# Vector-engine schedule of the attention output projection: residual adds, weight splits and deferred low halves of the normed activations

A Trainium2 kernel in raw Bass, reviewed for correctness before it was run.

## The reference

~~~python
import jax, jax.numpy as jnp
from jax import lax
import numpy as np
D_MODEL = 2048
BATCH = 1
SEQ = 256
DEPTH = 2
N_MIXERS = 2
EPS = 1e-6
CHUNK = 128
GMLP_WIDTH = D_MODEL
GMLP_GROUP = 128
GMLP_GROUPS = GMLP_WIDTH // GMLP_GROUP
HEAD_DIM = 128
HEADS_PER_GROUP = D_MODEL // 256
DILATION_CONFIGS = ((128, 1), (512, 4), (2048, 16))
N_DIL = len(DILATION_CONFIGS)
ATTN_WIDTH = HEADS_PER_GROUP * HEAD_DIM
QKV_WIDTH = 3 * N_DIL * ATTN_WIDTH
ROT_DIM = HEAD_DIM // 4
ROPE_THETA = 500000.0
FFN_DIM = 5632
CONV_WIDTH = 3
kernel_name = "hybrid_gmlp_dilated_attn_convffn"
def rms_norm(x, g):
    xf = x.astype(jnp.float32)
    y = xf * lax.rsqrt(jnp.mean(xf * xf, axis=-1, keepdims=True) + EPS)
    return (y * g.astype(jnp.float32)).astype(x.dtype)
def layer_norm(x, g, b):
    xf = x.astype(jnp.float32)
    mu = jnp.mean(xf, axis=-1, keepdims=True)
    xc = xf - mu
    var = jnp.mean(xc * xc, axis=-1, keepdims=True)
    y = xc * lax.rsqrt(var + EPS) * g.astype(jnp.float32) + b.astype(jnp.float32)
    return y.astype(x.dtype)
def rotary_tables(seq):
    pos = jnp.arange(seq, dtype=jnp.float32)
    inv = jnp.float32(ROPE_THETA) ** (-jnp.arange(0, ROT_DIM, 2, dtype=jnp.float32) / ROT_DIM)
    ang = pos[:, None] * inv[None, :]
    return jnp.cos(ang), jnp.sin(ang)
def apply_partial_rope(t, cos, sin):
    half = ROT_DIM // 2
    c = cos[None, :, None, None, :].astype(t.dtype)
    s = sin[None, :, None, None, :].astype(t.dtype)
    t1 = t[..., :half]
    t2 = t[..., half:ROT_DIM]
    return jnp.concatenate([t1 * c - t2 * s, t1 * s + t2 * c, t[..., ROT_DIM:]], axis=-1)
def gmlp_chunk_mixer(h, w_in, ln_g, ln_b, w_s, b_s, w_out):
    B, S, _ = h.shape
    z = jax.nn.gelu(h @ w_in)
    u, v = jnp.split(z, 2, axis=-1)
    v = layer_norm(v, ln_g, ln_b)
    vc = v.reshape(B, S // CHUNK, CHUNK, GMLP_GROUPS, GMLP_GROUP)
    causal = jnp.tril(jnp.ones((CHUNK, CHUNK), dtype=bool))
    ws = jnp.where(causal[None], w_s, 0).astype(v.dtype)
    mixed = jnp.einsum('gts,bnsgc->bntgc', ws, vc) + b_s.T[None, None, :, :, None].astype(v.dtype)
    return (u * mixed.reshape(B, S, GMLP_WIDTH)) @ w_out
def dilated_group_attention(q, k, v, window, dilation):
    B, S, H, E = q.shape
    d = dilation
    wb = window // dilation
    L = S // d
    nb = -(-L // wb)
    Lp = nb * wb
    pad_end = ((0, 0), (0, Lp - L), (0, 0), (0, 0), (0, 0))
    pad_front = ((0, 0), (wb, 0), (0, 0), (0, 0), (0, 0))
    def strided(t):
        return jnp.pad(t.reshape(B, L, d, H, E), pad_end)
    def context(t):
        tp = jnp.pad(t, pad_front).reshape(B, nb + 1, wb, d, H, E)
        return jnp.concatenate([tp[:, :-1], tp[:, 1:]], axis=2)
    qb = strided(q).reshape(B, nb, wb, d, H, E)
    kc = context(strided(k))
    vc = context(strided(v))
    s = jnp.einsum('bnqrhe,bnkrhe->bnrhqk', qb, kc).astype(jnp.float32) * (HEAD_DIM ** -0.5)
    qi = jnp.arange(wb)[:, None]
    kj = jnp.arange(2 * wb)[None, :]
    dist = wb + qi - kj
    band = (dist >= 0) & (dist <= wb)
    key_sub = jnp.arange(nb)[:, None] * wb - wb + jnp.arange(2 * wb)[None, :]
    mask = band[None] & (key_sub >= 0)[:, None, :]
    s = jnp.where(mask[None, :, None, None], s, -jnp.inf)
    m = jnp.max(s, axis=-1, keepdims=True)
    p = jnp.exp(s - m)
    den = jnp.sum(p, axis=-1, keepdims=True)
    lse = (m + jnp.log(den))[..., 0]
    o = jnp.einsum('bnrhqk,bnkrhe->bnqrhe', p / den, vc.astype(jnp.float32))
    o = o.reshape(B, Lp, d, H, E)[:, :L].reshape(B, S, H, E)
    lse = jnp.transpose(lse, (0, 1, 4, 2, 3)).reshape(B, Lp, d, H)[:, :L].reshape(B, S, H)
    return o, lse
def dilated_attention_mixer(h, w_qkv, w_o, cos, sin):
    B, S, _ = h.shape
    qkv = (h @ w_qkv).reshape(B, S, 3, N_DIL, HEADS_PER_GROUP, HEAD_DIM)
    q = apply_partial_rope(qkv[:, :, 0], cos, sin)
    k = apply_partial_rope(qkv[:, :, 1], cos, sin)
    v = qkv[:, :, 2]
    outs, lses = [], []
    for g, (window, dilation) in enumerate(DILATION_CONFIGS):
        o_g, l_g = dilated_group_attention(q[:, :, g], k[:, :, g], v[:, :, g], window, dilation)
        outs.append(o_g)
        lses.append(l_g)
    wts = jax.nn.softmax(jnp.stack(lses), axis=0)
    o = jnp.einsum('gbsh,gbshe->bshe', wts, jnp.stack(outs))
    return o.reshape(B, S, ATTN_WIDTH).astype(h.dtype) @ w_o
def conv_ffn(h, w_gate, w_up, conv_w, conv_b, w_down):
    g = h @ w_gate
    g = lax.conv_general_dilated(
        g, conv_w[:, None, :].astype(g.dtype), window_strides=(1,),
        padding=[(CONV_WIDTH - 1, 0)], dimension_numbers=('NWC', 'WIO', 'NWC'),
        feature_group_count=FFN_DIM) + conv_b.astype(g.dtype)
    return (jax.nn.silu(g) * (h @ w_up)) @ w_down
def setup_inputs(seed: int = 0) -> dict:
    key = jax.random.key(seed)
    ks = jax.random.split(key, 24)
    n_a = (DEPTH + 1) // 2
    n_b = DEPTH // 2
    f32 = jnp.float32
    def dense(k, shape, fan_in):
        return jax.random.normal(k, shape, f32) * (fan_in ** -0.5)
    def gain(k, shape):
        return 1.0 + 0.02 * jax.random.normal(k, shape, f32)
    return {
        "x": jax.random.normal(ks[0], (BATCH, SEQ, D_MODEL), f32),
        "a_ln": gain(ks[1], (n_a, D_MODEL)),
        "a_w_in": dense(ks[2], (n_a, D_MODEL, 2 * GMLP_WIDTH), D_MODEL),
        "a_sgu_ln_g": gain(ks[3], (n_a, GMLP_WIDTH)),
        "a_sgu_ln_b": 0.02 * jax.random.normal(ks[4], (n_a, GMLP_WIDTH), f32),
        "a_w_s": dense(ks[5], (n_a, GMLP_GROUPS, CHUNK, CHUNK), CHUNK),
        "a_b_s": gain(ks[6], (n_a, GMLP_GROUPS, CHUNK)),
        "a_w_out": dense(ks[7], (n_a, GMLP_WIDTH, D_MODEL), GMLP_WIDTH),
        "b_ln": gain(ks[8], (n_b, D_MODEL)),
        "b_w_qkv": dense(ks[9], (n_b, D_MODEL, QKV_WIDTH), D_MODEL),
        "b_w_o": dense(ks[10], (n_b, ATTN_WIDTH, D_MODEL), ATTN_WIDTH),
        "ffn_ln": gain(ks[11], (DEPTH, D_MODEL)),
        "ffn_w_gate": dense(ks[12], (DEPTH, D_MODEL, FFN_DIM), D_MODEL),
        "ffn_w_up": dense(ks[13], (DEPTH, D_MODEL, FFN_DIM), D_MODEL),
        "ffn_conv_w": dense(ks[14], (DEPTH, CONV_WIDTH, FFN_DIM), CONV_WIDTH),
        "ffn_conv_b": 0.02 * jax.random.normal(ks[15], (DEPTH, FFN_DIM), f32),
        "ffn_w_down": dense(ks[16], (DEPTH, FFN_DIM, D_MODEL), FFN_DIM),
        "final_ln": gain(ks[17], (D_MODEL,)),
    }
def reference(x, a_ln, a_w_in, a_sgu_ln_g, a_sgu_ln_b, a_w_s, a_b_s, a_w_out,
              b_ln, b_w_qkv, b_w_o, ffn_ln, ffn_w_gate, ffn_w_up, ffn_conv_w,
              ffn_conv_b, ffn_w_down, final_ln):
    cos, sin = rotary_tables(x.shape[1])
    h = x
    for i in range(DEPTH):
        j = i // N_MIXERS
        if i % N_MIXERS == 0:
            h = h + gmlp_chunk_mixer(rms_norm(h, a_ln[j]), a_w_in[j], a_sgu_ln_g[j],
                                     a_sgu_ln_b[j], a_w_s[j], a_b_s[j], a_w_out[j])
        else:
            h = h + dilated_attention_mixer(rms_norm(h, b_ln[j]), b_w_qkv[j], b_w_o[j], cos, sin)
        h = h + conv_ffn(rms_norm(h, ffn_ln[i]), ffn_w_gate[i], ffn_w_up[i],
                         ffn_conv_w[i], ffn_conv_b[i], ffn_w_down[i])
    return rms_norm(h, final_ln)
_drawn_inputs = setup_inputs
def setup_inputs(seed=0):
    import zlib
    import numpy as np
    out = dict(_drawn_inputs(seed))
    spreads = {}
    factors = {'a_ln': 3.035,
     'a_sgu_ln_g': 7.091,
     'a_sgu_ln_b': 6.998,
     'a_b_s': 4.583,
     'b_ln': 8.0,
     'ffn_ln': 3.277,
     'ffn_conv_b': 4.669,
     'final_ln': 2.82}
    for name, (base, spread) in spreads.items():
        noise = np.random.default_rng([zlib.crc32(name.encode()), seed]).standard_normal(out[name].shape)
        drawn = base * np.exp(spread * noise) if base else spread * noise
        out[name] = __import__('jax').numpy.asarray(drawn.astype(out[name].dtype))
    for name, factor in factors.items():
        out[name] = (out[name] * factor).astype(out[name].dtype)
    return out
~~~

## The kernel before

This version passed the check below.

Parts that the change does not touch are left out, as marked.

~~~python
from contextlib import ExitStack
import numpy as np
import concourse.bass as bass
from concourse import mybir
F32 = mybir.dt.float32
F32R = mybir.dt.float32r
BF16 = mybir.dt.bfloat16
ACT = mybir.ActivationFunctionType
ALU = mybir.AluOpType
AX_X = mybir.AxisListType.X
P = 128
S = 256
D = 2048
KT = D // P
FFN = 5632
FB = FFN // P
HEADS = 8
GROUPS = 3
E = 128
CHUNK = 128
EPS = 1e-6
ROT = E // 4
HALF = ROT // 2
THETA = 500000.0
DILATIONS = ((128, 1), (512, 4), (2048, 16))
MASKED = -1e30
UT = 8
RING = 4
AHEAD = 2
UC = UT * P
U_V = 0
U_U = U_V + KT * KT // UT
U_AO = U_U + KT * KT // UT
U_F0 = U_AO + KT * KT // UT
U_D0 = U_F0 + 2 * FB * KT // UT
U_QKV = U_D0 + KT * FB // UT
V_TILES = 4
V_BLOCKS = HEADS * GROUPS // V_TILES
V_UNITS = V_TILES * KT // UT
HEAD_UNITS = 2 * GROUPS * KT // UT
U_HEADS = U_QKV + (V_BLOCKS - 1) * V_UNITS
U_VLAST = U_HEADS + HEADS * HEAD_UNITS
U_WO = U_VLAST + V_UNITS
U_F1 = U_WO + KT * HEADS // UT
U_D1 = U_F1 + 2 * FB * KT // UT
UNITS = U_D1 + KT * FB // UT
P_U = 0
P_AO = P_U + KT // 2
P_F0 = P_AO + KT // 2
P_D0 = P_F0 + FB
P_QKV = P_D0 + KT // 2
HEAD_PAIRS = GROUPS
P_WO = P_QKV + HEADS * HEAD_PAIRS
P_F1 = P_WO + KT // 2
P_D1 = P_F1 + FB
X_LOADS = KT // 2
SQUARED_AT = {6: (0, 1), 7: (2,), 8: (3, 4), 9: (5,), 10: (6, 7)}
COLS = 4 * P
BLOCKS = D // COLS
BLOCK_UNITS = KT * 4 // UT
SKEW = 32
LINE = 256
LAST_UNITS = FB * 4 // UT
ENDING = RING
FIRST = 4 * KT // UT
FIRST_KT = UT // 2
DEEP_STAGES = {7: ((0, 0),), 8: ((0, 1),), 9: ((0, 2), (1, 0)), 10: ((0, 3), (1, 1)), 11: ((1, 2), (1, 3))}
C_BLN = 0
C_FLN = KT
C_CONV = 3 * KT
VECS = C_CONV + 2 * 4 * FB
ADDED_F0 = KT // 2
ADDED_QKV = 2 * (KT // 2)
ADDED_F1 = 3 * (KT // 2)
GAINS = {1: C_FLN, 2: C_BLN, 3: C_FLN + KT}
NORM_PAIRS = KT // 2
def pair_of(j):
    return bass.ds(2 * j, 2)
def one(c):
    return bass.ds(c, 1)
def gx_step(j):
    return 19 + 2 * j if j < NORM_PAIRS - 1 else 33
def wait_pos(eng, semaphore, value):
    if not isinstance(value, int) or value > 0:
        eng.wait_ge(semaphore, value)
Q0 = S + (GROUPS - 1) * P
SC = 2 * Q0
def by_parity(ap):
    return ap.rearrange("p (i r) -> p r i", r=2)
def parities(ap):
    return ap.rearrange("p (r i) -> p r i", r=2)
def trunk(nc, w_stream, x_t, gain_d, vecs_d, ln_row, ws_t, bs_row, mask_d, rope_d, fin_row, out):
    with ExitStack() as ctx:
        def sb(name, shape, dt=F32):
            return ctx.enter_context(nc.sbuf_tensor(name, shape, dt))
        def sem(name):
            return ctx.enter_context(nc.semaphore(name))
        row = 2 * S * 4
        sb("lead", [P, (-(-(-nc.sbuf_base // 64) * 64) % row) // 4])
        raw = [sb(f"raw{i}", [P, UC]) for i in range(RING)]
        w_hi = [sb(f"w_hi{i}", [P, UC + LINE // 4], F32R) for i in range(RING)]
        w_lo = [sb(f"w_lo{i}", [P, UC + LINE // 4], F32R) for i in range(RING)]
        h = sb("h", [P, KT, S])
        x_at = nc.sbuf_base + SKEW
        arena_at = x_at + KT * row
        arena_bytes = FB * row + LINE
        sb("moving", [P, (KT + FB) * 2 * S + (SKEW + LINE) // 4])
        X = nc.alloc_sbuf_tensor_at("X", [P, KT, 2 * S], F32R, offset=x_at)
        assert x_at % row == SKEW and arena_at % row == SKEW
        vecs = sb("vecs", [P, VECS])
        gain = sb("gain", [P, KT])
        tok_std = sb("tok_std", [P, 2])
        tok_rinv = sb("tok_rinv", [P, 2])
        v_rows = sb("v_rows", [P, 2, BLOCKS])
        v_sum = sb("v_sum", [P, 2])
        v_shift = sb("v_shift", [P, 2])
        v_squares = sb("v_squares", [P, 2, 2])
        v_var = sb("v_var", [P, 2])
# ... lines 119 to 142 left out
        BLK = S * 4
        V = place("V", 0, [P, 2, D])
        U = place("U", KT * BLK, [P, KT, S])
        GX = place("GX", 2 * KT * BLK, [P, KT, 2 * S], F32R)
        at = 4 * KT * BLK
        WS = place("WS", at, [P, KT, P])
        BS = place("BS", at + 8 * BLK, [P, KT, P])
# ... lines 150 to 154 left out
        OX = place("OX", 0, [P, HEADS, 2 * S], F32R)
        at = HEADS * 2 * BLK
        QK = [place(f"QK{i}", at + i * 6 * BLK, [P, GROUPS, 2, S]) for i in range(2)]
        at += 12 * BLK
        VA = place("VA", at, [P, 2, HEADS * GROUPS * E])
# ... lines 160 to 172 left out
        Z = nc.alloc_sbuf_tensor_at("Z", [P, 2, D], F32, offset=x_at)
        y_junk = nc.alloc_sbuf_tensor_at("y_junk", [P, 2, COLS], F32, offset=x_at + 2 * D * 4)
        fin_gain = nc.alloc_sbuf_tensor_at("fin_gain", [P, D], F32, offset=x_at + 3 * D * 4)
        acc = [ctx.enter_context(nc.psum_tensor(f"acc{i}", [P, 2, 2 * S], F32)) for i in range(2)]
        sc_ps = ctx.enter_context(nc.psum_tensor("sc_ps", [P, 3, 512], F32))
        sc_flat = sc_ps[:, :, :].rearrange("p b c -> p (b c)")
        misc = ctx.enter_context(nc.psum_tensor("misc", [P, 512], F32))
# ... lines 180 to 203 left out
        hcopied = sem("hcopied")
        pair_summed = sem("pair_summed")
        half_added = sem("half_added")
        pair_taken = sem("pair_taken")
# ... lines 208 to 280 left out
        def placed(tiles, slot, u, a=0, b=UC):
            at = SKEW // 4 if u < U_U or U_QKV <= u < U_HEADS or U_VLAST <= u < U_WO else 0
            return tiles[slot][:, at + a:at + b]
        def by_chunk(ap):
# ... lines 285 to 293 left out
        def _(sp):
# ... lines 295 to 306 left out
            sp.dma_start(vecs[:, :], vecs_d).then_inc(vecs_landed, 16)
            with sp.Fori(1, UNITS // RING) as q:
                for slot in range(RING):
                    sp.wait_ge(lo_ready, RING * q + (slot + 1 - RING))
# ... lines 311 to 325 left out
        def _(pool):
# ... lines 327 to 333 left out
            def norm_sums(n, pairs):
                pool.wait_ge(ms_ready, n)
                nc.gpsimd.memset(ssum[:, :], 0.0).then_inc(ss_clear, 1)
                pool.wait_ge(ss_clear, n + 1)
                with pool.Fori(0, pairs) as i:
                    pool.wait_ge(squared, pairs * (n - 1) + 1 + i)
                    pool.wait_ge(ss_added, pairs * n + i)
# ... lines 341 to 371 left out
        def _(act):
            def split_step(first, s, rounds=0):
                c = first + s + AHEAD
                slot, q = c % RING, rounds + c // RING
                act.wait_ge(raw_landed[slot], 16 * q + 16)
                wait_pos(act, units_done, RING * rounds + (c + 1 - RING))
                nc.scalar.activation(placed(w_hi, slot, c), raw[slot][:, :], ACT.Copy).then_inc(hi_ready, 1)
            def settled():
                act.wait_ge(vecs_landed, 16)
            def high_copy(pair, s, done):
                act.wait_ge(units_done, done)
                nc.scalar.activation(hc[:, :, :], acc[s][:, :, 0:S], ACT.Copy).then_inc(hcopied, 1)
            def square_pair(n, pr):
                nc.scalar.activation(sq[:, :, :], h[:, pair_of(pr), :], ACT.Square).then_inc(squared, 1)
            def norm_pair(n, pr):
                wait_pos(act, ss_added, NORM_PAIRS * n + pr)
                settled()
                for b in range(2):
                    to, source = X[:, 2 * pr + b, 0:S], h[:, 2 * pr + b, :]
                    if n == 2:
                        to, source = parities(to), by_parity(source)
                    nc.scalar.activation(to, source, ACT.Copy,
                                         scale=vecs[:, one(GAINS[n] + 2 * pr + b)]).then_inc(x_hi, 1)
                square_pair(n, pr)
            def rms(n):
                act.wait_ge(ms_ready, n + 1)
# ... lines 398 to 404 left out
            def v_square(n):
# ... lines 406 to 408 left out
                nc.scalar.activation(v_junk[:, :], V[:, t, D // 2 * half:D // 2 * (half + 1)], ACT.Square,
                                     bias=v_shift[:, t:t + 1], accum_out=v_squares[:, t, half:half + 1])\
                    .then_inc(v_squared, 1)
            def gelu_evac(pair, pr, stage, s, dst, done):
                if stage == 0:
                    high_copy(pair, s, done)
                if stage == 1:
                    act.wait_ge(pair_taken, pair + 1)
                    settled()
                    nc.scalar.activation(dst[:, pair_of(pr), :], gu[:, :, 2:S + 2], ACT.Gelu_apprx_tanh)\
                        .then_inc(gelued, 1)
            def residual(n, pair, pr):
                act.wait_ge(pair_summed, pair + 1)
                norm_pair(n, pr)
            def down_copy(c):
                act.wait_ge(units_done, U_D0 + LAST_UNITS * (c + 1))
# ... lines 425 to 428 left out
            def h_turn(n):
                act.wait_ge(h_to_turn, n + 1)
                act.wait_ge(x_ready, 4 * KT)
                act.wait_ge(squared, 3 * NORM_PAIRS)
                nc.scalar.activation(h[:, 2 * n:2 * n + 2, :].rearrange("p a b -> p (a b)"), turned[n % 4], ACT.Copy)\
                    .then_inc(h_turned, 1)
# ... lines 435 to 468 left out
            def ffn(layer, u0, p0, ud, pd):
                if layer == 0:
                    rms(1)
                else:
                    for s in range(4, 12):
# ... lines 474 to 476 left out
                        for c, stage in DEEP_STAGES.get(s, ()):
                            if stage == 0:
                                wait_pos(act, pair_summed, p0 + c)
                            ffn_evac(1, p0 + c, c, stage, c, u0 + FIRST - 1 + c)
                    for s in range(4, 12):
# ... lines 482 to 484 left out
                        for n in (0, 1) if s == 4 else (s - 3,):
                            if n < NORM_PAIRS:
                                h_turn(n)
                with act.Fori(2 * layer, FB // 2) as i:
                    for s in range(4, 12):
                        c = s // 4 - 1
                        split_step(u0, s, rounds=2 * i)
                        ffn_evac(layer, p0 + 2 * i + c, 2 * i + c, s % 4, c, u0 + 8 * i + 4 * (c + 1))
                if layer == 0:
                    for s in range(4, BLOCKS * LAST_UNITS + 4):
                        split_step(ud, s)
                        c, k = s // LAST_UNITS - 1, s % LAST_UNITS
                        if c >= 0 and k == 0:
                            down_copy(c)
                        if c >= 0 and k in (2, 3):
                            residual(2, pd + 2 * c + k - 2, 2 * c + k - 2)
            def last_down():
                for s in range(4, BLOCKS * LAST_UNITS):
                    if U_D1 + s + AHEAD < UNITS:
                        split_step(U_D1, s)
                    if s % LAST_UNITS < 2 and s >= LAST_UNITS:
                        y_square(s // LAST_UNITS - 1, s % LAST_UNITS)
                nc.scalar.activation(tsum[:, 0, 0:1], eps[:, :], ACT.Sqrt).then_inc(rms_ready, 1)
# ... lines 508 to 544 left out
            for k in range(4, KT * KT // UT + 4):
# ... lines 546 to 550 left out
                if k == 8:
                    act.wait_ge(v_var_ready, 1)
                    act.wait_ge(cleared, 4)
                    nc.scalar.activation(v_std[:, :], v_var[:, :], ACT.Sqrt, bias=eps[:, :], scale=1.0 / D)\
                        .then_inc(v_std_ready, 1)
                for jg in range(NORM_PAIRS):
                    if k == gx_step(jg):
                        act.wait_ge(gated, jg + 1)
                        act.wait_ge(v_normed, 2 * BLOCKS)
                        nc.scalar.activation(GX[:, pair_of(jg), 0:S], U[:, pair_of(jg), :], ACT.Copy).then_inc(gx_hi, 1)
            for s in range(4, 12):
                split_step(U_AO, s)
                if s in (7, 8):
                    residual(1, P_AO + s - 7, s - 7)
            with act.Fori(1, KT // 4) as i:
                for s in range(4, 12):
                    c = s // 4 - 1
                    split_step(U_AO, s, rounds=2 * i)
                    if s % 4 == 0:
                        residual(1, P_AO + 2 * i + c, 2 * i + c)
            ffn(0, U_F0, P_F0, U_D0, P_D0)
            def va_evac(b, done):
# ... lines 573 to 576 left out
            def evac(h_, m, stage):
                pair, par = P_QKV + HEAD_PAIRS * h_ + m, h_ % 2
                if stage == 0:
                    act.wait_ge(units_done, U_HEADS + HEAD_UNITS * h_ + 4 * (m + 1))
                    act.wait_ge(pair_summed, pair)
                    nc.scalar.activation(hc[:, :, :], acc[(pair - P_QKV + 1) % 2][:, :, 0:S], ACT.Copy).then_inc(hcopied, 1)
                if stage == 1:
# ... lines 584 to 604 left out
            def head_step(h_, t):
                last = h_ - 1
                if last >= 0:
                    if t in (0, 1):
                        evac(last, GROUPS - 1, t)
                    if t == 0 and 0 < last < HEADS - 1:
                        head_out(last - 1)
                    if t == 4:
                        softmax_exp(last)
                    if t == (8 if h_ < HEADS else 7):
                        p_turn(last)
                if h_ < HEADS and t >= 4 and t % 4 < 2:
                    evac(h_, t // 4 - 1, t % 4)
            for s in range(4, (V_BLOCKS - 1) * V_UNITS):
                split_step(U_QKV, s)
                if s == V_UNITS:
                    rms(2)
                    nc.scalar.activation(tok_std[:, :], misc[:, S:S + 2], ACT.Sqrt, bias=eps[:, :]).then_inc(tok_rms, 1)
                if s == V_UNITS + 1 or s > V_UNITS and s % V_UNITS == 0:
                    va_evac(s // V_UNITS - 1, U_QKV + s // V_UNITS * V_UNITS)
            for h_ in range(HEADS):
                for t in range(HEAD_UNITS):
                    split_step(U_HEADS + HEAD_UNITS * h_, t)
                    if h_ == 0 and t == 0:
                        va_evac(V_BLOCKS - 2, U_HEADS)
                    head_step(h_, t)
# ... lines 631 to 633 left out
            last = HEADS - 1
            va_evac(V_BLOCKS - 1, U_WO)
            split_step(U_WO, 0)
            head_out(last - 1)
            split_step(U_WO, 1)
            head_out(last)
            with act.Fori(0, 4) as i:
                for s in range(2, 6):
                    c = s // 2 - 1
                    split_step(U_WO, s, rounds=i)
                    if s % 2:
                        residual(3, P_WO + 2 * i + c, 2 * i + c)
            for s in range(2, 4):
                split_step(U_F1, s)
            ffn(1, U_F1, P_F1, U_D1, P_D1)
            last_down()
        @block.vector
        def _(dve):
            def split_step(first, s, rounds=0):
                c = first + s + AHEAD
                slot = c % RING
                dve.wait_ge(hi_ready, RING * rounds + c + 1)
                nc.vector.tensor_tensor(placed(w_lo, slot, c), raw[slot][:, :], placed(w_hi, slot, c), ALU.subtract)\
                    .then_inc(lo_ready, 1)
            def sum_pair(pair, s, added):
                dve.wait_ge(hcopied, pair + 1 - added)
                nc.vector.tensor_tensor(tsum[:, :, :], hc[:, :, :], acc[s][:, :, S:2 * S], ALU.add)\
                    .then_inc(pair_summed, 1)
            def inverse_rms(n):
                dve.wait_ge(rms_ready, n + 2)
# ... lines 664 to 667 left out
                dve.wait_ge(rinv_ready, n + 1)
            def x_low(n, pr):
                for b in range(2):
                    dve.wait_ge(x_hi, KT * n + 2 * pr + b + 1)
                    to, source, high = X[:, 2 * pr + b, S:2 * S], h[:, 2 * pr + b, :], X[:, 2 * pr + b, 0:S]
                    if n == 2:
                        to, source, high = parities(to), by_parity(source), parities(high)
                    nc.vector.scalar_tensor_tensor(to, source, vecs[:, one(GAINS[n] + 2 * pr + b)], high,
                                                   ALU.mult, ALU.subtract).then_inc(x_ready, 1)
            def take_pair(pair):
                dve.wait_ge(pair_summed, pair + 1)
                nc.vector.tensor_tensor(gu[:, :, 2:S + 2], tsum[:, :, :], over(rinv, 2), ALU.mult)\
                    .then_inc(pair_taken, 1)
# ... lines 681 to 683 left out
            def add_to_h(blocks_, source, done, summed, halves):
# ... lines 685 to 687 left out
                dve.wait_ge(half_added, halves + 1)
                nc.vector.tensor_tensor(h[:, blocks_, :], to, source[:, :, S:2 * S], ALU.add).then_inc(pair_summed, 1)
            def residual(n, pair, pr, s, done):
                add_to_h(pair_of(pr), acc[s][:, :, :], done, pair, NORM_PAIRS * (n // 2) + pr)
            def ffn_evac(layer, pair, j, stage, s):
                f = FB * layer + j
# ... lines 694 to 712 left out
            def ffn(layer, u0, p0, ud, pd):
                if layer == 0:
                    inverse_rms(1)
                else:
                    for s in range(4, 12):
# ... lines 718 to 720 left out
                        for c, stage in DEEP_STAGES.get(s, ()):
                            ffn_evac(1, p0 + c, c, stage, c)
                with dve.Fori(layer, FB // 2) as i:
                    for s in range(4, 12):
                        c = s // 4 - 1
                        split_step(u0, s, rounds=2 * i)
                        ffn_evac(layer, p0 + 2 * i + c, 2 * i + c, s % 4, c)
                if layer == 0:
                    for s in range(4, BLOCKS * LAST_UNITS + 4):
                        split_step(ud, s)
                        c, k = s // LAST_UNITS - 1, s % LAST_UNITS
                        if c >= 0 and k in (2, 3):
                            pr = 2 * c + k - 2
                            dve.wait_ge(down_turned, pr + 1)
                            nc.vector.tensor_tensor(h[:, pair_of(pr), :], turned[pr % 4].rearrange("p (a b) -> p a b", a=2),
                                                    h[:, pair_of(pr), :], ALU.add).then_inc(pair_summed, 1)
                            dve.wait_ge(pair_summed, pd + pr + 1)
                            x_low(2, pr)
            def y_add(c, t):
                if c < BLOCKS - 1 or t:
                    dve.wait_ge(units_done, U_D1 + LAST_UNITS * (c + 1))
                else:
                    dve.wait_ge(first_half_done, 1)
                dve.wait_ge(h_turned, NORM_PAIRS)
                nc.vector.tensor_tensor(turned_h(t, c), by_tile(acc[c % 2][:, t, :]), turned_h(t, c), ALU.add)\
                    .then_inc(y_added, 1)
# ... lines 747 to 836 left out
            for k in range(4, KT * KT // UT + 4):
# ... lines 838 to 840 left out
                if k == 33:
                    dve.wait_ge(gelued, P_U + NORM_PAIRS)
                    dve.wait_ge(mix_ready, KT)
                    nc.vector.tensor_tensor(by_chunk(U[:, KT - 2:, :]), by_chunk(U[:, KT - 2:, :]),
                                            mixed_pair(NORM_PAIRS - 1), ALU.mult).then_inc(gated, 1)
                    gx_low(NORM_PAIRS - 1)
                split_step(U_U, k)
                if k % 4 == 0 and k < 32:
                    scale_pair(P_U + j, j % 2)
                if k == 7:
# ... lines 851 to 859 left out
                if 0 <= g < KT:
                    mix_bias(g)
                for jg in range(NORM_PAIRS - 1):
                    if k == gx_step(jg):
                        gx_low(jg)
            for s in range(4, 12):
                split_step(U_AO, s)
                if s in (7, 8):
                    residual(1, P_AO + s - 7, s - 7, s - 7, U_AO + s)
                    x_low(1, s - 7)
            with dve.Fori(1, KT // 4) as i:
                for s in range(4, 12):
                    c = s // 4 - 1
                    split_step(U_AO, s, rounds=2 * i)
                    if s % 4 == 0:
                        residual(1, P_AO + 2 * i + c, 2 * i + c, c, U_AO + 8 * i + 4 * (c + 1))
                        x_low(1, 2 * i + c)
            ffn(0, U_F0, P_F0, U_D0, P_D0)
            def va_evac(b, done):
# ... lines 879 to 881 left out
            def evac(h_, m, stage):
                pair, par = P_QKV + HEAD_PAIRS * h_ + m, h_ % 2
                if stage == 0:
                    dve.wait_ge(hcopied, pair + 1 - ADDED_QKV)
                    nc.vector.tensor_tensor(tsum[:, :, :], hc[:, :, :], acc[(pair - P_QKV + 1) % 2][:, :, S:2 * S], ALU.add)\
                        .then_inc(pair_summed, 1)
                    dve.wait_ge(pair_summed, pair + 1)
                    nc.vector.tensor_tensor(QK[par][:, m, :, :], tsum[:, :, :], over(rinv, 2), ALU.mult)\
                        .then_inc(pair_taken, 1)
# ... lines 891 to 912 left out
                    dve.wait_ge(masked, 2 * h_ + t + 1)
                    nc.vector.reduce_max(nmax[:, t:t + 1], sm[:, a:b], AX_X, negate=True).then_inc(maxed, 1)
            def normalize(h_):
                dve.wait_ge(exped, 2 * h_ + 2)
                nc.vector.reciprocal(rrec[:, :], rsum[:, :]).then_inc(rsum_inv, 1)
                dve.wait_ge(rsum_inv, h_ + 1)
                for t, (a, b, _) in enumerate(score_parts):
                    nc.vector.tensor_scalar(sm[:, a:b], sm[:, a:b], rrec[:, t:t + 1], None, ALU.mult)\
                        .then_inc(normed, 1)
            def head_out(h_):
                dve.wait_ge(o_hi, h_ + 1)
                nc.vector.tensor_tensor(by_parity(OX[:, h_, S:2 * S]), parities(out_ps[h_ % 2]), by_parity(OX[:, h_, 0:S]),
                                        ALU.subtract).then_inc(o_ready, 1)
            def head_step(h_, t):
                last = h_ - 1
                if last >= 0:
                    if t in (0, 1):
                        evac(last, GROUPS - 1, t)
                    if t == 0 and 0 < last < HEADS - 1:
                        head_out(last - 1)
                    if t == 3:
                        mask_scores(last)
                    if t == 5:
                        normalize(last)
                if h_ < HEADS and t >= 4 and t % 4 < 2:
                    evac(h_, t // 4 - 1, t % 4)
            for s in range(4, (V_BLOCKS - 1) * V_UNITS):
                split_step(U_QKV, s)
                if s == V_UNITS:
                    inverse_rms(2)
                    dve.wait_ge(tok_rms, 2)
                    nc.vector.reciprocal(tok_rinv[:, :], tok_std[:, :]).then_inc(tok_rinv_ready, 1)
                    dve.wait_ge(tok_rinv_ready, 2)
                if s == V_UNITS + 1 or s > V_UNITS and s % V_UNITS == 0:
                    va_evac(s // V_UNITS - 1, U_QKV + s // V_UNITS * V_UNITS)
            for h_ in range(HEADS):
                for t in range(HEAD_UNITS):
                    split_step(U_HEADS + HEAD_UNITS * h_, t)
                    if h_ == 0 and t == 0:
                        va_evac(V_BLOCKS - 2, U_HEADS)
                    head_step(h_, t)
            for t in range(V_UNITS):
                split_step(U_VLAST, t)
                head_step(HEADS, t)
            last = HEADS - 1
            va_evac(V_BLOCKS - 1, U_WO)
            split_step(U_WO, 0)
            head_out(last - 1)
            split_step(U_WO, 1)
            head_out(last)
            with dve.Fori(0, 4) as i:
                for s in range(2, 6):
                    c = s // 2 - 1
                    if s % 2 == 0:
                        residual(3, P_WO + 2 * i + c, 2 * i + c, c, U_WO + 4 * i + 2 * (c + 1))
                    split_step(U_WO, s, rounds=i)
                    if s % 2:
                        x_low(3, 2 * i + c)
            for s in range(2, 4):
                split_step(U_F1, s)
            ffn(1, U_F1, P_F1, U_D1, P_D1)
            last_down()
        @block.tensor
        def _(pe):
            def multiply(u, slot, tiles, needs=None):
                pe.wait_ge(lo_ready, u + 1)
                for n, (bank, moving, kt, first, last) in enumerate(tiles):
                    if needs:
                        needs(kt)
                    hi = w_hi[slot][:, n * P:(n + 1) * P]
                    lo = w_lo[slot][:, n * P:(n + 1) * P]
                    nc.tensor.matmul(bank, hi, moving[:, kt, :], start=first, stop=False)
                    op = nc.tensor.matmul(bank[:, S:2 * S], lo, moving[:, kt, 0:S], start=False, stop=last)
                op.then_inc(units_done, 1)
            def tiles_of(pair_set, moving, k_tiles, n):
                at = [n * UT + t for t in range(UT)]
                return [(acc[pair_set][:, a // k_tiles, :], moving, a % k_tiles, a % k_tiles == 0,
                         a % k_tiles == k_tiles - 1) for a in at]
            def token_unit(u, slot, pair_set, moving, k0, k_tiles, needs=None, half=None):
                if half is None:
                    pe.wait_ge(lo_ready, u + 1)
                for j in range(2):
                    if half is not None:
                        pe.wait_ge((lo_half, lo_ready)[j], 1)
                    kt = k0 + j
                    if needs:
                        needs(kt)
                    hi, lo = (placed(w, slot, u, COLS * j, COLS * (j + 1)) for w in (w_hi, w_lo))
                    for t in range(2):
                        bank = acc[pair_set][:, t, :]
                        xh, xl = moving[:, kt, P * t:P * (t + 1)], moving[:, kt, S + P * t:S + P * (t + 1)]
                        nc.tensor.matmul(bank, xh, hi, start=(kt == 0), stop=False)
                        nc.tensor.matmul(bank, xl, hi, start=False, stop=False)
                        op = nc.tensor.matmul(bank, xh, lo, start=False, stop=(kt == k_tiles - 1))
                op.then_inc(units_done, 1)
            def two_pairs(u, pair, moving, k_tiles, needs=None, after=None):
                per = 2 * k_tiles // UT
                for n in range(2 * per):
                    if n % per == 0:
                        wait_pos(pe, pair_summed, pair + n // per - 1)
                    multiply(u + n, n % RING, tiles_of(n // per, moving, k_tiles, n % per),
                             needs if n < k_tiles // UT else None)
                    if after:
                        after(n)
            def mean_square(n):
                pe.wait_ge(ss_added, NORM_PAIRS * (n + 1))
                for b in range(2):
                    op = nc.tensor.matmul(misc[:, 0:S], mean_w[:, :], ssum[:, b * S:(b + 1) * S],
                                          start=(b == 0), stop=(b == 1))
                op.then_inc(ms_ready, 1)
            def token_mean_square(n, part):
                pe.wait_ge(ss_added, NORM_PAIRS * (n + 1))
                for t in range(2):
                    for b in range(2):
# ... lines 1027 to 1029 left out
            def pairs_by_depth(u, pair, moving, needs, n=None, ms_at=5):
                for k in range(FIRST):
                    p, at = k % 2, k // 2 * FIRST_KT
                    if k < 2:
                        wait_pos(pe, pair_summed, pair + p - 1)
                    multiply(u + k, k % RING, [(acc[p][:, b, :], moving, kt, kt == 0, kt == KT - 1)
                                               for kt in range(at, at + FIRST_KT) for b in range(2)],
                             needs if p == 0 else None)
                    if n is not None and k == ms_at:
                        mean_square(n)
            def product(u0, p0, pairs, moving, k_tiles, needs, n=None, ms_at=3, deep=False, turn=None):
# ... lines 1041 to 1046 left out
                if turn:
                    two_pairs(u0 + per, p0 + 2, moving, k_tiles, None, turn)
                with pe.Fori(2 if turn else 1, pairs // 2) as i:
                    two_pairs(u0 + per * i, p0 + 2 * i, moving, k_tiles)
            def h_turn(n):
# ... lines 1052 to 1056 left out
            def last_down():
                pe.wait_ge(hid_ready, FB * 2)
                for c in range(BLOCKS):
                    if c < 2:
                        pe.wait_ge(pair_summed, P_D1 - 1 + c)
                    else:
                        pe.wait_ge(y_added, 2 * (c - 1))
                    u0 = U_D1 + LAST_UNITS * c
                    for n in range(LAST_UNITS - (ENDING if c == BLOCKS - 1 else 0)):
                        def needs(kt, c=c):
                            if c == 0 and kt == FB - 1:
                                pe.wait_ge(hid_ready, FB * 2 + 1)
                        token_unit(u0 + n, (u0 + n) % RING, c % 2, hid, 2 * n, FB, needs)
# ... lines 1070 to 1087 left out
            def down_turn(c):
                pe.wait_ge(down_copied, 2 * (c + 1))
                for pr in (2 * c, 2 * c + 1):
                    if pr > 3:
                        pe.wait_ge(pair_summed, P_D0 + pr - 3)
                    for k in range(4):
                        a = P * (2 * (pr % 2) + k // 2)
                        op = nc.tensor.transpose(turned[pr % 4][:, P * k:P * (k + 1)], down_of(c)[:, k % 2, a:a + P],
                                                 ident[:, :])
                    op.then_inc(down_turned, 1)
            def first_down():
                pe.wait_ge(hid_ready, FB)
                for c in range(BLOCKS):
                    if c < 2:
                        pe.wait_ge(pair_summed, P_D0 - 1 + c)
                    else:
                        pe.wait_ge(down_copied, 2 * (c - 1))
                    for n in range(LAST_UNITS):
                        def needs(kt, c=c):
                            if c == 0 and kt == FB - 1:
                                pe.wait_ge(hid_ready, FB + 1)
                        u = U_D0 + LAST_UNITS * c + n
                        token_unit(u, u % RING, c % 2, hid, 2 * n, FB, needs)
                        if c and n == 0:
                            down_turn(c - 1)
            pe.wait_ge(warm_set, 2)
# ... lines 1114 to 1117 left out
            for u in range(BLOCKS * BLOCK_UNITS):
                c = u // BLOCK_UNITS
                if c > 1 and u % BLOCK_UNITS == 0:
                    pe.wait_ge(v_gelued, 2 * (c - 1))
                token_unit(U_V + u, u % RING, c % 2, X, 2 * (u % BLOCK_UNITS), KT, normed_ready(0) if c == 0 else None,
# ... lines 1123 to 1126 left out
            for k in range(KT * KT // UT):
                if k % 4 == 0:
                    if k < 8:
                        pe.wait_ge(v_gelued, 6 + k // 2)
                    wait_pos(pe, pair_summed, P_U + k // 4 - 1)
                multiply(U_U + k, k % RING, tiles_of(k // 4 % 2, X, KT, k % 4))
                g = k - 12
# ... lines 1134 to 1163 left out
            def attend(h_):
# ... lines 1165 to 1172 left out
                for t in range(2):
                    for g in range(1, GROUPS):
                        op = nc.tensor.matmul(out_ps[h_ % 2][:, P * t:P * (t + 1)], v(g, t),
                                              both[:, t, S + P * (g - 1):S + P * g], start=False,
                                              stop=(t == 1 and g == GROUPS - 1))
                op.then_inc(attended, 1)
            def of_last(h_, t):
                if h_ >= 0:
                    if t == 2:
                        scores(h_)
                    if t == 6:
                        p_turn(h_)
                    if t == 9 and h_ < HEADS - 2:
                        attend(h_)
            def v_block(b, u0, needs=None):
                for n in range(V_UNITS):
                    u = u0 + n
                    token_unit(u, u % RING, b % 2, X, 2 * n, KT, needs)
                    if b == 0 and n == 0:
                        down_turn(BLOCKS - 1)
                    if b == 0 and n == V_UNITS - 1:
                        token_mean_square(2, lambda b, t: by_parity(ssum[:, S * b:S * (b + 1)])[:, t, :])
                        mean_square(2)
# ... lines 1196 to 1204 left out
            for h_ in range(HEADS):
                for t in range(HEAD_UNITS):
                    m = t // 4
                    pair = HEAD_PAIRS * h_ + m
                    if t % 4 == 0:
# ... lines 1210 to 1212 left out
                        else:
                            pe.wait_ge(pair_summed, P_QKV + pair - 1)
                    u = U_HEADS + HEAD_UNITS * h_ + t
                    multiply(u, u % RING, [(acc[(pair + 1) % 2][:, t % 4 // 2, :], X, kt, kt == 0, kt == KT - 1)
                                           for kt in range(t % 2 * UT, t % 2 * UT + UT)])
                    of_last(h_ - 1, t)
            pe.wait_ge(pair_summed, P_WO - 1)
            v_block(V_BLOCKS - 1, U_VLAST)
            last = HEADS - 1
# ... lines 1222 to 1229 left out
            early = range(HEADS - 2)
            pe.wait_ge(lo_ready, U_WO + 1)
            pe.wait_ge(pair_summed, P_WO)
            out_part(0, early)
            attend(last - 1)
            pe.wait_ge(lo_ready, U_WO + 2)
            out_part(1, early)
            attend(last)
            pe.wait_ge(lo_ready, U_WO + 3)
            out_part(2, early)
            pe.wait_ge(o_ready, HEADS - 1)
# ... lines 1241 to 1243 left out
            for n in range(3):
                out_part(n, [HEADS - 1]).then_inc(units_done, 1)
            multiply(U_WO + 3, 3, out_tiles(3, range(HEADS)))
            with pe.Fori(1, KT // 4) as i:
                two_pairs(U_WO + 4 * i, P_WO + 2 * i, OX, HEADS)
            product(U_F1, P_F1, FB, X, KT, normed_ready(3), 3, deep=True, turn=h_turn)
            last_down()
def blocks(w):
# ... lines 1252 to 1291 left out
def kernel(x, a_ln, a_w_in, a_sgu_ln_g, a_sgu_ln_b, a_w_s, a_b_s, a_w_out, b_ln, b_w_qkv, b_w_o,
           ffn_ln, ffn_w_gate, ffn_w_up, ffn_conv_w, ffn_conv_b, ffn_w_down, final_ln):
    import concourse.bacc as bacc
    from concourse.bass_utils import run_bass_kernel_spmd
    f = np.asarray
# ... lines 1297 to 1312 left out
    args = [nc.dram_tensor(name, a.shape, F32, kind="ExternalInput").ap() for name, a in arrays.items()]
    out = nc.dram_tensor("out", (S, D), F32, kind="ExternalOutput").ap()
# ... lines 1315 to 1318 left out
~~~

## The change

While the attention output projection runs, the vector engine adds each finished pair of blocks into `h`, splits upcoming weight units, and forms the low halves of the scaled activations for the second FFN. Each `x_low` used to follow its own residual within the same pair's steps, so the vector engine waited for the scalar engine's high copy on every pair. The loop is now unrolled and `x_low` trails its residual by `LOW_LATER` pairs, so the high copy is normally ready when it is needed. A direct wait on `pair_summed` before each residual replaces the ordering that the old `x_low` wait provided, and the last three low halves are interleaved with the first FFN splits.

~~~diff
--- before.py
+++ after.py
@@ -64,8 +64,9 @@
 ENDING = RING
 FIRST = 4 * KT // UT
 FIRST_KT = UT // 2
 DEEP_STAGES = {7: ((0, 0),), 8: ((0, 1),), 9: ((0, 2), (1, 0)), 10: ((0, 3), (1, 1)), 11: ((1, 2), (1, 3))}
+LOW_LATER = 3
 C_BLN = 0
 C_FLN = KT
 C_CONV = 3 * KT
 VECS = C_CONV + 2 * 4 * FB
@@ -959,18 +960,20 @@
             split_step(U_WO, 0)
             head_out(last - 1)
             split_step(U_WO, 1)
             head_out(last)
-            with dve.Fori(0, 4) as i:
-                for s in range(2, 6):
-                    c = s // 2 - 1
-                    if s % 2 == 0:
-                        residual(3, P_WO + 2 * i + c, 2 * i + c, c, U_WO + 4 * i + 2 * (c + 1))
-                    split_step(U_WO, s, rounds=i)
-                    if s % 2:
-                        x_low(3, 2 * i + c)
-            for s in range(2, 4):
-                split_step(U_F1, s)
+            for s in range(2, 2 * NORM_PAIRS + 2):
+                pr = s // 2 - 1
+                if s % 2 == 0:
+                    dve.wait_ge(pair_summed, P_WO + pr)
+                    residual(3, P_WO + pr, pr, pr % 2, U_WO + 2 * (pr + 1))
+                split_step(U_WO, s)
+                if s % 2 and pr >= LOW_LATER:
+                    x_low(3, pr - LOW_LATER)
+            for k in range(LOW_LATER):
+                x_low(3, NORM_PAIRS - LOW_LATER + k)
+                if k < 2:
+                    split_step(U_F1, 2 + k)
             ffn(1, U_F1, P_F1, U_D1, P_D1)
             last_down()
         @block.tensor
         def _(pe):
~~~

## The check

The check is the build for the chip, then a run in the instruction-level simulator with its race detector on. The run must end, and the outputs must be finite and agree with the reference within bounds. The ways it can end:

A. it passes
B. a data race: two accesses to the same memory (SBUF, PSUM or DRAM) that nothing orders, a PSUM bank conflict among them
C. a semaphore race: a wait that different increments can meet, or an increment or clear that is not ordered with a wait and can change what the wait sees
D. deadlock or hang: instructions wait on each other for ever, whether the build finds the cycle, the simulator stops, or the run times out
E. NaN or inf turns up in an output or on the way
F. wrong values: finite, but they differ from the reference by more than the check allows
G. a read of memory that was never written or still holds another tile's data, or an access out of bounds
H. the build refuses the kernel: no space, an operand or instruction that the hardware rules do not allow, or a check of the builder such as low-precision accumulation
I. the chip stops the program with an error

## The review, before the run

**Scratch between consecutive residuals (most at risk).** `add_to_h` makes two adds through `to`, and the lines that define `to` are not shown. If it is the shared `tsum`, residual `pr` overwrites bytes that the second add of `pr-1` reads. The old order came round through ACT: `pair_summed`, ACT's `residual`, `x_hi`, then DVE's `x_low`. With `x_low` three pairs late that path is gone.

The new `dve.wait_ge(pair_summed, P_WO + pr)` replaces it. The second add of pair `P_WO+pr-1` raises the count to exactly `P_WO+pr`. At `pr = 0` all 24 head pairs are already summed by DVE itself, and PE waits on the same value. If `to` is `h` in place, the wait is merely redundant. Within a residual, `half_added` still orders the two adds: 8 counts come from the first projection, then 9 to 16 here.

**Index equivalence.** Old `4*i + s` covers 2..17; the new `s` covers 2..17.
- Split units are U_WO+4..U_WO+19, where U_WO = 504 and U_F1 = 520. The two `U_F1` splits then cover 524 and 525, with no gap or repeat.
- `placed` gives offset 0 for all of these units in both forms.
- `pr % 2` equals the old `c`, and `U_WO + 2 * (pr + 1)` equals `U_WO + 4i + 2(c+1)`.
- `x_low` runs for 0..4 at pr = 3..7, then 5, 6, 7. That is eight calls and 16 `x_ready` increments, in ascending order, which prefix waits by PE rely on.

**Deadlock.** ACT does splits s = 2, 3, then residual 0, then 4, 5, residual 1, and so on. Its `norm_pair(3, pr)` needs `pair_summed` P_WO+pr+1, `ss_added` and the vectors landed, never `x_ready`. DVE's `x_low(3, pr-3)` therefore waits on ACT work that depends on earlier DVE adds but on no later `x_low`.

At the tail, the split of unit 524 needs ACT's high half, which needs `units_done` 521, so PE must finish unit 520. That unit reads kt 0..3, meaning `x_low` 0 and 1, done at s = 9 and 11. Unit 525 needs PE unit 521, which reads the same kt and waits for `pair_summed` = P_F1, already complete. The next split, 526, needs unit 522 with kt 4..7, from `x_low` 2 and 3. Pairs 5 to 7 are all issued before `ffn(1)`, so later units and ACT's wait for `x_ready` of `4 * KT` are reachable. No cycle exists.

**h.** `x_low` reads pair pr-3 after residuals on other pairs. The next writer of those bytes is ACT's `h_turn`, which waits for all 64 `x_ready`. The write of `h` before the read is ordered through `x_hi`, because ACT first waited on `pair_summed`.

**X.** The late low half goes to `X[:, ..., S:2S]`. Its previous reader, the last V block, finished before the projection units. PE's next reads go through `normed_ready(3)`. Units with p = 1 take no `needs`, but read only the kt that the preceding p = 0 unit waited for.

**acc banks.** DVE still waits on `units_done` before reading. PE reuses a set only after `pair_summed` shows that its previous pair was added. `pair_summed` now no longer implies the `x_low` of the pair before, but no reader of the low half uses it for that.

**Weight ring.** `w_lo` reuse is ordered by `hi_ready`, behind ACT's `units_done` wait; `raw` reuse is ordered by `lo_ready`. Neither changes.

**First FFN evacuation.** `sum_pair(P_F1)` waits on `hcopied`, which ACT raises only after `pair_summed` reaches P_F1. So `tsum` is free of residual 7.

**Semaphores.** In the code shown, `pair_summed`, `x_ready`, `lo_ready` and `half_added` are raised by DVE alone, and `x_hi` and `hi_ready` by ACT alone. All waits are monotone thresholds.

**Numerics and build.** Operands and arithmetic are unchanged, and no memory is added. Static `split_step` calls and a DVE wait on its own `pair_summed` are already used elsewhere.

The place that deserves least trust is the hidden start of `add_to_h`, since the removed `x_hi` round trip ordered whatever scratch it uses. The added wait covers every scratch that the second add releases.

Chances: A 93%, B 3%, C 1%, D 1%, E 0.3%, F 0.7%, G 0.4%, H 0.4%, I 0.2%.

Forecast: A.

## The result

The version passed the check. It also gave the right result on a Trainium2 chip.

## An earlier try

An earlier version of this change failed with a data race:

~~~text
RaceCondition: Single-core race (core 0)
WRITE(tsum) without proper synchronization with prior op READ(tsum) which is DVE instruction #1114, but this WRITE is only synchronized with DVE instructions through #1113.
Prior Instruction I-4312 : DVE TensorTensor wait:S[half_added]>=9 out=[dt.float32@h_set:[[4096, 128], [1, 512]]] in=[dt.float32@tsum_set:[[512, 128], [1, 512]], dt.float32@acc0_set+256:[[1024, 128], [512, 2], [1, 256]]] op=AluOpType.add  update:S[pair_summed]++1
Current Instruction I-4318 : DVE TensorTensor wait:S[units_done]>=508 out=[dt.float32@tsum_set:[[512, 128], [1, 512]]] in=[dt.float32@h_set+512:[[4096, 128], [1, 512]], dt.float32@acc1_set:[[1024, 128], [512, 2], [1, 256]]] op=AluOpType.add  update:S[half_added]++1
~~~

From that version to this one:

~~~diff
--- before.py
+++ after.py
@@ -958,18 +958,19 @@
             last = HEADS - 1
             va_evac(V_BLOCKS - 1, U_WO)
             split_step(U_WO, 0)
             head_out(last - 1)
             split_step(U_WO, 1)
             head_out(last)
             for s in range(2, 2 * NORM_PAIRS + 2):
                 pr = s // 2 - 1
                 if s % 2 == 0:
+                    dve.wait_ge(pair_summed, P_WO + pr)
                     residual(3, P_WO + pr, pr, pr % 2, U_WO + 2 * (pr + 1))
                 split_step(U_WO, s)
                 if s % 2 and pr >= LOW_LATER:
                     x_low(3, pr - LOW_LATER)
             for k in range(LOW_LATER):
                 x_low(3, NORM_PAIRS - LOW_LATER + k)
                 if k < 2:
                     split_step(U_F1, 2 + k)
             ffn(1, U_F1, P_F1, U_D1, P_D1)
~~~

## Which parts matter

Each of these was run through the same check:

- the change without its part at lines 963 to 972 (from `with dve.Fori(0, 4) as i:`) of the kernel before: passed the check

## Why

**`tsum` between one residual and the next.** The earlier try settles this place. It differed from this version by one line, `dve.wait_ge(pair_summed, P_WO + pr)`, and failed with `WRITE(tsum) without proper synchronization with prior op READ(tsum)`.

The tool text fixes the trips.
- The prior instruction waits `S[half_added]>=9`, which is `NORM_PAIRS * (3 // 2) + 0 + 1`. It is therefore the second add of residual `pr = 0`, which reads `tsum` and raises `pair_summed`.
- The current instruction waits `S[units_done]>=508`. `U_WO` is 504, so `U_WO + 2 * (pr + 1)` gives `pr = 1`. It is the first add of that residual, which writes `tsum`.

Both run on the vector engine. The detector did not take program order as proof that the read had finished.

**Why nothing else covered it.** In the old loop `x_low(3, 2 * i + c)` followed each residual. It waited on `x_hi`, which the scalar engine raises only after `act.wait_ge(pair_summed, pair + 1)`. That round trip ordered the second add before the next residual.

With `x_low` three pairs late, its own `x_hi` wait covers only much earlier adds, and the closest other paths shown fall one pair short.
- The `hi_ready` wait of split `s = 3` comes from a scalar-engine split that stands before that engine's residual 0.
- The `units_done` wait for pair `pr` rests on tensor-engine work that waited only for `pair_summed` up to `P_WO + pr - 1`. The missing add raises the count to `P_WO + pr`.

**Why the value is exact.** `P_WO` is 92, and residual `pr - 1` ends by raising `pair_summed` to `92 + pr`. A value one lower would let the same pair race. A value one higher would make the vector engine wait for an increment that comes only after the wait. Both slips are worked out from the code; not run.

**No wait in a circle.** The scalar engine's `norm_pair` waits for `ss_added` and the vectors, and its `residual` for `pair_summed`. None of these is a wait for `x_ready`, so no late `x_low` waits there for another low half.

At the tail, the first `U_F1` split produces unit 524. Its high half needs `units_done` 521, so unit 520 must finish. Unit 520 reads `kt` 0 to 3, which are pairs 0 and 1, and their `x_low` calls ran at `s = 9` and `s = 11`. A delay of eight pairs would leave only pair 0 done before that split, and by the same count it should hang; not run.

**Counts and indices.** The new `s` covers 2 to 17, as did `4 * i + s`. Splits still produce units `U_WO + 4` to `U_WO + 19`, then 524 and 525. Five `x_low` calls in the loop and three after it make eight, in ascending order.

**`h` and `X`.** The residuals that overtake a late `x_low` write other pairs of `h`. The later `h_turn` waits `act.wait_ge(x_ready, 4 * KT)`, which is 64, the full count after the last late call.

**What the evidence leaves open.** The run without lines 963 to 972 keeps the old loop and an unused `LOW_LATER`, so its pass says nothing about the parts of the new loop. Other values of `LOW_LATER` were not run, and no run shows whether the new order is faster. The body of `normed_ready` is not visible; its ordering of the late low halves is supported by the pass.

## On a chip

This version also gave the right result on a Trainium2 chip, so for these inputs the pass carried over. Nothing shown says whether the chip would go wrong without the added wait: on the Trainium skill's page "VectorE: DVE Perf Modes" the measured hazard is a same-engine read after a write, while this one is a write after a read.

## The review in hindsight

The forecast was right, and the deciding step was the first section. It saw that "residual `pr` overwrites bytes that the second add of `pr-1` reads" if `to` is `tsum` and that the removed `x_hi` round trip had ordered the two, and it showed that the second add "raises the count to exactly `P_WO+pr`". The earlier try's message confirms both the buffer and the pair of instructions.

One gap is small but real. The review says "that path is gone" without checking whether the `hi_ready` or `units_done` waits also carried the order. The code shown answers this: both stop one pair short, and the earlier try, which lacked the added wait, raced. The forecast did not depend on it, because the wait was present.

The counts of splits, `x_low` calls and tail units hold against the code.

## What to carry to other kernels

When a step is moved later in one engine's stream, list what its waits ordered besides its own operands. Here a wait for another engine's result was also what protected a scratch tile reused by the same engine. For every other wait left in between, count which increment it implies: being one short is enough for a race, and while the same compute engine still overwrites the same scratch tile, the replacement must be a wait for something that cannot be reached before the last reader has finished, or an explicit drain.
